# A change to a kernel

A Trainium2 kernel in raw Bass. Each change is traced through the code before it is run; then its result is given, and at the end why.

## The inputs

From the reference program:

~~~python
D_MODEL = 1024
BATCH = 1
SEQ = 1024
DEPTH = 1
DEC_BATCH = 8
DEC_SEQ = 4
PAST_LEN = 2048
PAGE_SIZE = 128
D_MIX = D_MODEL
D_SSM = D_MIX // 2
D_DIFF = D_MIX - D_SSM
P_SSM = 64
H_SSM = D_SSM // P_SSM
N_STATE = 128
SSM_GROUPS = 2
HEADS_PER_GROUP = H_SSM // SSM_GROUPS
CONV_W = 4
CONV_DIM = D_SSM + 2 * SSM_GROUPS * N_STATE
SSD_CHUNK = 128
DH_DIFF = 64
H_DIFF = D_DIFF // (2 * DH_DIFF)
Q_BLOCK = 128
N_BUCKETS = 32
REL_MAX_DIST = 128
N_KEYS = 128
N_EXPERTS = N_KEYS * N_KEYS
PEER_HEADS = 8
PEER_TOPK = 16
D_KEY = 256
PEER_BLOCK = 128
PLE_DIM = 256
IN_COLS = D_SSM + CONV_DIM + H_SSM + 3 * D_DIFF
SPLIT_AT = (D_SSM, D_SSM + CONV_DIM, D_SSM + CONV_DIM + H_SSM,
            D_SSM + CONV_DIM + H_SSM + D_DIFF, D_SSM + CONV_DIM + H_SSM + 2 * D_DIFF)
NEG_INF = -1e30
RMS_EPS = 1e-6
kernel_name = 'hybrid_ssd_diffattn_peer_step'
~~~

The reference program's inputs, by name, type and shape:

~~~text
x_prompt: float32 [1, 1024, 1024]
x_sample: float32 [8, 4, 1024]
cache_k: float32 [1, 160, 128, 4, 2, 64]
cache_v: float32 [1, 160, 128, 4, 128]
state_ssm: float32 [1, 8, 8, 64, 128]
state_conv: float32 [1, 8, 3, 1024]
page_table: int32 [8, 16]
p_prompt: float32 [1, 1, 1024, 256]
p_sample: float32 [1, 8, 4, 256]
g_mix: float32 [1, 1024]
w_in: float32 [1, 1024, 3080]
conv_w: float32 [1, 4, 1024]
conv_b: float32 [1, 1024]
dt_bias: float32 [1, 8]
a_log: float32 [1, 8]
d_skip: float32 [1, 8]
g_ssm_norm: float32 [1, 512]
lam_q1: float32 [1, 64]
lam_k1: float32 [1, 64]
lam_q2: float32 [1, 64]
lam_k2: float32 [1, 64]
g_diff_norm: float32 [1, 128]
rel_bias: float32 [32, 4]
w_out: float32 [1, 1024, 1024]
g_ffn: float32 [1, 1024]
w_query: float32 [1, 1024, 2048]
sub_keys: float32 [1, 2, 128, 128]
expert_u: float32 [1, 16384, 1024]
expert_v: float32 [1, 16384, 1024]
w_ple: float32 [1, 256, 1024]
w_ple_gate: float32 [1, 1024, 1024]
g_ple: float32 [1, 1024]
g_final: float32 [1024]
~~~

## The kernel

This version passes the check below. Parts that the changes do not touch are left out, as marked.

~~~python
import math
from contextlib import ExitStack
import concourse.bass as bass
from concourse import mybir
F32 = mybir.dt.float32
I32 = mybir.dt.int32
U32 = mybir.dt.uint32
ALU = mybir.AluOpType
ACT = mybir.ActivationFunctionType
AX_X = mybir.AxisListType.X
ds = bass.ds
P = 128
D = 1024
KT = D // P
SEQ = 1024
PT = SEQ // P
NT = PT + 1
DEC_B, DEC_S = 8, 4
DEC = DEC_B * DEC_S
REP = P // DEC
D_SSM = 512
HS, PS, NS = 8, 64, 128
G = 2
CONV_W = 4
CONV_DIM = 1024
HD, DH = 4, 64
DV = 512
IN_COLS = 3080
C_Z, C_X, C_DT, C_Q, C_K, C_V = 0, 512, 1536, 1544, 2056, 2568
PAGES, PAGE = 16, 128
PAST = PAGES * PAGE
NEG = -1e30
EPS = 1e-6
LAM_INIT = 0.8 - 0.6 * math.exp(0.0)
X_OFF = PAST + DEC_S - 1
LINE = 3200
FAN = 2 * SEQ - 1
FAN_AT = X_OFF - (SEQ - 1)
KEYS = 128
PH, TOPK = 8, 16
SLOTS = PH * TOPK
PLE = 256
class Stage:
    def __init__(self, nc, ctx, tag):
        self.nc, self.ctx, self.tag, self.sems, self.pool_sems = nc, ctx, tag, {}, []
    def sb(self, name, shape, dt=F32):
        return self.ctx.enter_context(self.nc.sbuf_tensor(f"{self.tag}_{name}", shape, dt))
    def ps(self, name, shape, dt=F32):
        return self.ctx.enter_context(self.nc.psum_tensor(f"{self.tag}_{name}", shape, dt))
    def sem(self, name):
        s = self.ctx.enter_context(self.nc.semaphore(f"{self.tag}_{name}"))
        self.sems[name] = s
        return s
    def pool_sem(self, name):
        s = self.sem(name)
        self.pool_sems.append(s)
        return s
    def end_pass(self):
        nums = [s.num for s in self.sems.values()]
        if self.pool_sems:
            own = [s.num for s in self.pool_sems]
            self.nc.gpsimd.dma_reset(range(min(own), max(own) + 1))
        self.nc.multi_engine_barrier(list(self.nc.engines), sems_to_clear=range(min(nums), max(nums) + 1))
class Tally:
    def __init__(self, eng, sem):
        self.eng, self.sem, self.n = eng, sem, 0
    def did(self, ins):
        self.n += 1
        ins.then_inc(self.sem, 1)
        return self.n
    def settle(self):
        self.eng.wait_ge(self.sem, self.n)
    def step(self, ins):
        self.did(ins)
        self.settle()
        return self.n
def rows_of(vec, n=P):
    return vec.rearrange("(a n) -> a n", a=1).to_broadcast([n, vec.shape[0]])
def spread(vec, n=P):
    flat = vec.flatten()
    return bass.AP(flat.tensor, flat.offset, [[0, n], [1, flat.shape[-1]]])
def wide(ap, shape):
    return ap.unsqueeze(len(ap.shape)).to_broadcast(shape)
class Tables:
# ... lines 85 to 103 left out
    def vector(self, dve):
# ... lines 105 to 112 left out
        for n, (a, w) in enumerate(self.chunks):
            dve.wait_ge(self.line_mm, n + 1)
            v.did(dve.tensor_tensor(self.below[:, a:a + w], self.ps[n % 2][0:HD, 0:w], self.below[:, a:a + w], ALU.add))
    def tensor(self, pe):
        pe.wait_ge(self.v_done, 4)
        for n, (a, w) in enumerate(self.chunks):
# ... lines 119 to 124 left out
def project(nc, t, early):
    with ExitStack() as ctx:
# ... lines 127 to 129 left out
        st = Stage(nc, ctx, "pj")
        w = st.sb("w", [P, KT, IN_COLS])
        g = st.sb("g", [P, D])
        ident = st.sb("ident", [P, P])
        x = st.sb("x", [P, D])
        sq = st.sb("sq", [P, D])
        a = st.sb("a", [P, D])
# ... lines 137 to 157 left out
        def norm_act(act):
# ... lines 159 to 161 left out
            root(act, rs[:], ssq[:], D, eps[:]).then_inc(rooted, 1)
# ... lines 163 to 173 left out
        def take(act, dve=None):
            eng, half = (act, 0) if dve is None else (dve, 1)
            eng.wait_ge(turned, 1)
# ... lines 177 to 180 left out
        with ExitStack() as brief:
            tables = Tables(nc, brief, t, bank[0:2])
            with nc.Block() as block:
# ... lines 184 to 190 left out
                def _(act):
# ... lines 192 to 194 left out
                    for n, (_, c0, cols, _) in enumerate(plan):
# ... lines 196 to 217 left out
        with nc.Fori(0, NT) as i:
            with nc.Block() as block:
                @block.sync
                def _(sp):
                    sp.dma_start(x[:], t["x_all"][ds((i + 1) * P, P), :]).then_inc(x_in, 16)
                    row = ds(i * P, P)
                    sp.wait_ge(out_a, 1)
                    sp.dma_start(t["k_all"][row, :], o_k[:]).then_inc(stored, 16)
                    sp.wait_ge(out_v, 1)
                    sp.dma_start(t["v_all"][row, :], o_v[:]).then_inc(stored, 16)
                    sp.wait_ge(out_a, 2)
                    sp.dma_start(t["qT"][row, :], o_q[:]).then_inc(stored, 16)
                    sp.wait_ge(k_taken, 1)
                    sp.dma_start(t["kT"][row, :], o_kT[:]).then_inc(stored, 16)
                    sp.wait_ge(out_v, 2)
                    sp.dma_start(t["z"][row, :], o_z[:]).then_inc(stored, 16)
# ... lines 234 to 237 left out
                    sp.dma_start(t["dt"][row, :], o_dt[:]).then_inc(stored, 16)
# ... lines 239 to 262 left out
                def _(pe):
                    for n, (name, c0, cols, _) in enumerate(plan):
# ... lines 265 to 293 left out
def ssd(nc, t, sample):
    R, NB = (DEC, DEC_B) if sample else (P, 1)
    HALF = NS * 2
    with ExitStack() as ctx:
        st = Stage(nc, ctx, "ss" if sample else "sp")
# ... lines 299 to 353 left out
        def load(sp, row, i, beside=False):
# ... lines 355 to 365 left out
            sp.dma_start(dt_raw[:], t["dt"][row, :]).then_inc(z_in, 16)
            if beside:
                sp.wait_ge(gate_ready, 1)
            sp.dma_start(z[:], t["z"][row, :]).then_inc(z_in, 16)
# ... lines 370 to 412 left out
        class Inner:
            def __init__(self, beside):
                self.beside = beside
            def after(self, eng, sem, n):
                if self.beside:
                    eng.wait_ge(sem, n)
# ... lines 419 to 516 left out
        class Outer:
            @staticmethod
            def sync(sp, row):
# ... lines 520 to 527 left out
                else:
                    sp.dma_start(t["mix"][row, 0:D_SSM], y[:]).then_inc(stored, 16)
# ... lines 530 to 607 left out
        def outer_block(row):
            with nc.Block() as block:
                @block.sync
                def _(sp):
                    Outer.sync(sp, row)
# ... lines 613 to 681 left out
class Early:
# ... lines 683 to 686 left out
        st = Stage(self.stage.nc, ctx, "eb")
# ... lines 688 to 690 left out
    def fetch(self, eng, t, first, count):
        n_pool = t["cache_v"].shape[0]
        for j in range(count):
            page = eng.value_load(self.pages[0:1, ds(first + j, 1)], min_val=0, max_val=n_pool - 1)
            for dst, src, sem in ((self.kT, t["cache_kT"], self.k_in), (self.val, t["cache_v"], self.v_in)):
                eng.dma_start(dst[:, ds(first + j, 1), :].rearrange("p a n -> p (a n)"),
                              src[ds(page, 1), :, :].rearrange("a p n -> p (a n)")).then_inc(sem, 16)
def attend_prompt(nc, t, early):
    with ExitStack() as ctx:
        lasting = Stage(nc, ctx, "apl")
        rest_in = lasting.sem("rest_in")
        st = Stage(nc, ctx, "ap")
# ... lines 703 to 736 left out
        def load_head(eng, h, sem):
            cols = slice(h * P, (h + 1) * P)
            for dst, src in ((kT, t["kT"]), (qT, t["qT"])):
                eng.dma_start(dst[:, h, :].rearrange("p (j k) -> p j k", k=P),
                              src[0:SEQ, cols].rearrange("(j p) k -> p j k", p=P)).then_inc(sem, 16)
            eng.dma_start(bias[:, h, :], bass.AP(t["fan"].tensor, h * P * FAN + SEQ - 1 - (PT - 1) * P,
                                                 [[FAN - 1, P], [1, SEQ]])).then_inc(sem, 16)
            eng.dma_start(val[:, :, cols], t["v_all"][0:SEQ, cols].rearrange("(j p) e -> p j e", p=P)).then_inc(sem, 16)
# ... lines 745 to 937 left out
def attend_sample(nc, t, early):
    NR, NW = 2 * HD * DEC_S, HD * DEC_S
    NKEY = PAST + DEC_S
    with ExitStack() as ctx:
        st = Stage(nc, ctx, "as")
# ... lines 943 to 984 left out
        def new_keys(eng, b, slot):
            kt = t["kT"][SEQ:SEQ + P, :].rearrange("p (h q) -> p h q", h=HD)
            eng.dma_start(kN[slot][:], kt[:, :, ds(b * DEC_S, DEC_S)]).then_inc(k_in[slot], 16)
        def new_values(eng, b, slot, sem):
            eng.dma_start(vN[slot][:], t["v_all"][ds(SEQ + b * DEC_S, DEC_S), :]).then_inc(sem, 16)
        def fetch_keys(eng, b, slot):
            for p in range(PAGES):
                page = eng.value_load(pages[0:1, ds(b * PAGES + p, 1)], min_val=0, max_val=N_POOL - 1)
                eng.dma_start(kT[slot][:, p, :], k_pool[ds(page, 1), :, :].rearrange("a p n -> p (a n)")).then_inc(
                    k_in[slot], 16)
            new_keys(eng, b, slot)
        def fetch_values(eng, b, slot):
            for p in range(PAGES):
                page = eng.value_load(pages[0:1, ds(b * PAGES + p, 1)], min_val=0, max_val=N_POOL - 1)
                eng.dma_start(val[slot][:, p, :], v_pool[ds(page, 1), :, :].rearrange("a p n -> p (a n)")).then_inc(
                    v_in[slot], 16)
            new_values(eng, b, slot, v_in[slot])
# ... lines 1002 to 1099 left out
                                pe.wait_ge(k_in[0], FETCHED)
                                pe.wait_ge(maxed, 2)
                            make_scores(pe, 1 - j)
                        if j:
                            pe.wait_ge(mix_ready, 1)
                            pe.wait_ge(w_taken, 2)
                        for p in range(PAGES):
                            pe.matmul(p_w[:, p, :], s[j][:, p * PAGE:(p + 1) * PAGE], mix[j][:], start=True, stop=True)
                        pe.matmul(p_w[0:DEC_S, PAGES, :], s[j][:, PAST:], mix[j][:], start=True, stop=True).then_inc(
                            weighed, 1)
                        pe.wait_ge(w_taken, 2 * j + 2)
                        if j:
                            pe.wait_ge(v_in[1], FETCHED)
                            pe.wait_ge(o_taken, 1)
                        for p in range(PAGES):
                            pe.matmul(p_o[:], wT[:, p, :], val[j][:, p, :], start=(p == 0), stop=False)
                        pe.matmul(p_o[:], wT[0:DEC_S, PAGES, :], vN[j][:], start=False, stop=True).then_inc(mixed, 1)
                @block.vector
                def _(dve):
                    v = Tally(dve, v_done)
                    for j in range(ahead):
                        queries(dve, 2 * i + 1 + j, 1 - j)
                    for j in range(2):
                        if j < ahead:
                            if j:
                                dve.wait_ge(weighed, 1)
                            soften(dve, v, 1 - j, j)
                        dve.wait_ge(weighed, j + 1)
                        if j:
                            dve.wait_ge(mixed, 1)
                        dve.tensor_copy(wT[:, 0:PAGES, :], p_w[:, 0:PAGES, :]).then_inc(w_taken, 1)
                        dve.tensor_copy(wT[0:DEC_S, PAGES, :], p_w[0:DEC_S, PAGES, :]).then_inc(w_taken, 1)
                        dve.wait_ge(mixed, j + 1)
                        dve.tensor_copy(o_all[:, ds(2 * i + j, 1), :].rearrange("p a e -> p (a e)"), p_o[:]).then_inc(o_taken, 1)
                @block.scalar
                def _(act):
                    for j in range(ahead):
                        grow(act, 1 - j, j)
                @block.gpsimd
                def _(pool):
                    fetch_values(pool, 2 * i + 1, 1)
                    if not last:
                        pool.wait_ge(mixed, 1)
                        fetch_values(pool, 2 * i + 2, 0)
                        pool.wait_ge(v_in[0], FETCHED)
            st.end_pass()
        with nc.Fori(0, DEC_B // 2 - 1) as i:
            two_sequences(i, False)
        two_sequences(DEC_B // 2 - 1, True)
        with nc.Block() as block:
            @block.scalar
            def _(act):
                act.wait_ge(first, 16)
                for h in range(HD):
                    if h:
                        act.wait_ge(squared, h)
                    act.activation(sq[:], o[:, h, :], ACT.Square, accum_out=ssq[:, h:h + 1]).then_inc(squared, 1)
                act.wait_ge(squared, HD)
                root(act, rs[:], ssq[:], 2 * DH, eps[:DEC]).then_inc(rooted, 1)
            @block.vector
            def _(dve):
                v = Tally(dve, v_done)
                dve.wait_ge(first, 16)
                dve.wait_ge(rooted, 1)
                v.step(dve.reciprocal(rs[:], rs[:]))
                for h in range(HD):
                    dve.scalar_tensor_tensor(out=o[:, h, :], in0=o[:, h, :], scalar=rs[:, h:h + 1], in1=gd[:],
                                             op0=ALU.mult, op1=ALU.mult).then_inc(o_done, 1)
            @block.sync
            def _(sp):
                flat = o[:].rearrange("p h e -> p (h e)")
                for h in range(HD):
                    cols = slice(h * P, (h + 1) * P)
                    sp.dma_start(t["mix"][SEQ:SEQ + DEC, D_SSM + h * P:D_SSM + (h + 1) * P].rearrange(
                        "(b s) e -> s b e", s=DEC_S), o_all[h * DEC_S:(h + 1) * DEC_S, :, cols]).then_inc(consts, 16)
                sp.wait_ge(consts, 16 * HD)
                sp.dma_start(flat, t["mix"][SEQ:SEQ + DEC, D_SSM:]).then_inc(first, 16)
                sp.wait_ge(o_done, HD)
                for r in range(REP):
                    sp.dma_start(t["mix"][SEQ + r * DEC:SEQ + (r + 1) * DEC, D_SSM:], flat).then_inc(stored, 16)
# ... lines 1180 to 1190 stand in the diff
        wq = st.sb("wq", [P, KT, 2 * PH * KEYS])
        keysT = st.sb("keysT", [P, 2, KEYS])
        ident = st.sb("ident", [P, P])
        fold = st.sb("fold", [P, DEC])
        g = st.sb("g", [P, D])
# ... lines 1196 to 1202 stand in the diff
        dots = st.sb("dots", [P, SLOTS])
        act_out = st.sb("act_out", [P, SLOTS])
        coef = st.sb("coef", [P, SLOTS])
        diag = st.sb("diag", [P, DIAGS, P])
        h1_cur = st.sb("h1_cur", [P, D])
        h1 = st.sb("h1", [P, D])
        m = st.sb("m", [P, D])
        aT = st.sb("aT", [P, KT, P])
        ssq, rs = (st.sb(n, [P, 1]) for n in ("ssq", "rs"))
        qT = [st.sb(f"qT{k}", [P, 4, P]) for k in range(2)]
        s = st.sb("s", [P, 4, KEYS])
        s_less = st.sb("s_less", [P, 4, KEYS])
        top = st.sb("top", [P, 4, TOPK])
        top_i = st.sb("top_i", [P, 4, TOPK], U32)
        top_f = st.sb("top_f", [P, 4, TOPK])
        cand = st.sb("cand", [P, 2, TOPK, TOPK])
        cand_less = st.sb("cand_less", [P, 2, TOPK * TOPK])
        best = st.sb("best", [P, 2, TOPK])
        pos = st.sb("pos", [P, 2 * TOPK], U32)
        side_i = st.sb("side_i", [P, 2, 2 * TOPK], U32)
        side = st.sb("side", [P, 2, 2 * TOPK])
        hot = st.sb("hot", [P, 2, 2 * TOPK, TOPK])
        pick = st.sb("pick", [P, 2, 2 * TOPK])
        idx_f = st.sb("idx_f", [P, 2 * TOPK])
        neg = st.sb("neg", [P, 2])
        total = st.sb("total", [P, 2])
        idx_next = st.sb("idx_next", [P, SLOTS], I32)
        gate_next = st.sb("gate_next", [P, SLOTS])
        acc = [st.ps(f"acc{k}", [P, 512]) for k in range(2)]
        pt = [st.ps(f"pt{k}", [P, 512]) for k in range(2)]
        pq = [st.ps(f"pq{k}", [P, 4, P]) for k in range(2)]
        pk = [st.ps(f"pk{k}", [P, 4, KEYS]) for k in range(2)]
        consts, wo_in, v_done, idx_ready, copied, stored = (
            st.sem(n) for n in ("consts", "wo_in", "v_done", "idx_ready", "copied", "stored"))
        wq_in = [st.sem(f"wq_in{n}") for n in range(4)]
        u_used, v_used, gelu_done, coef_ready, diag_ready, folded, h2_ready = (
            st.sem(n) for n in ("u_used", "v_used", "gelu_done", "coef_ready", "diag_ready", "folded", "h2_ready"))
        (x_in, f_turned, f_taken_a, f_taken_v, projected, h1_ready, squared, rooted, m_ready, q_made, q_taken, s_made,
         s_taken, ranked, grown) = (
            st.sem(n) for n in (
                "x_in", "f_turned", "f_taken_a", "f_taken_v", "projected", "h1_ready", "squared", "rooted", "m_ready",
                "q_made", "q_taken", "s_made", "s_taken", "ranked", "grown"))
        came = [st.pool_sem(f"came{k}") for k in range(RING)]
        def pause(steps):
            return (None for _ in range(steps))
        class Front:
            def __init__(self, row):
                self.row = row
            def sync(self, sp):
                sp.dma_start(m[:], t["mix"][self.row, :]).then_inc(x_in, 16)
                sp.dma_start(h1[:], t["x_all"][self.row, :]).then_inc(x_in, 16)
            @staticmethod
            def tensor(pe, first=False):
                def turn():
                    for k in range(KT):
                        mm = pe.transpose(pt[k // 4][:, (k % 4) * P:(k % 4 + 1) * P], m[:, k * P:(k + 1) * P], ident[:])
                    mm.then_inc(f_turned, 1)
                pe.wait_ge(x_in, 32)
                turn()
                yield from pause(4)
                pe.wait_ge(f_taken_a, 1)
                pe.wait_ge(f_taken_v, 1)
                if first:
                    pe.wait_ge(wo_in, 16 * KT)
                for n in range(2):
                    for k in range(KT):
                        mm = pe.matmul(pt[n][:], aT[:, k, :], wo[:, k, n * 512:(n + 1) * 512],
                                       start=(k == 0), stop=(k == KT - 1))
                        if k % 2:
                            if k == KT - 1:
                                mm.then_inc(projected, 1)
                            yield
                yield from pause(7)
                pe.wait_ge(m_ready, 1)
                turn()
                yield from pause(4)
                pe.wait_ge(f_taken_a, 2)
                pe.wait_ge(f_taken_v, 2)
                behind = 0 if first else 1
                for n in range(4 + behind):
# ... lines 1283 to 1306 left out
            def scalar(act):
# ... lines 1308 to 1321 left out
                root(act, rs[:], ssq[:], D, eps[:]).then_inc(rooted, 1)
# ... lines 1323 to 1336 left out
            def vector(dve, v):
# ... lines 1338 to 1359 left out
                                         op1=ALU.mult).then_inc(m_ready, 1)
                yield from pause(4)
                take(2)
                yield from pause(12)
                for n in range(4):
                    dve.wait_ge(s_made, n + 1)
                    dve.tensor_copy(s[:], pk[n % 2][:]).then_inc(s_taken, 1)
                    dve.wait_ge(s_taken, n + 1)
                    for j in range(4):
                        v.did(dve.max(top[:, j, 0:8], s[:, j, :]))
                    yield
                    v.settle()
                    for j in range(4):
                        v.did(dve.match_replace(s_less[:, j, :], top[:, j, 0:8], s[:, j, :], NEG))
                    yield
                    v.settle()
                    for j in range(4):
                        v.did(dve.max(top[:, j, 8:16], s_less[:, j, :]))
                    yield
                    for j in range(4):
                        v.did(dve.max_index(top_i[:, j, 0:8], top[:, j, 0:8], s[:, j, :]))
                    yield
                    v.settle()
                    for j in range(4):
                        v.did(dve.max_index(top_i[:, j, 8:16], top[:, j, 8:16], s_less[:, j, :]))
                    yield
                    for h in range(2):
                        v.did(dve.tensor_tensor(cand[:, h], wide(top[:, 2 * h, :], [P, TOPK, TOPK]),
                                                top[:, 2 * h + 1:2 * h + 2, :].to_broadcast([P, TOPK, TOPK]), ALU.add))
                    yield
                    v.settle()
                    v.did(dve.tensor_copy(top_f[:], top_i[:]))
                    if n:
                        divide(n - 1)
                    flat = [cand[:, h].rearrange("p a b -> p (a b)") for h in range(2)]
                    for h in range(2):
                        v.did(dve.max(best[:, h, 0:8], flat[h]))
                    yield
                    v.settle()
                    for h in range(2):
                        v.did(dve.match_replace(cand_less[:, h, :], best[:, h, 0:8], flat[h], NEG))
                    v.did(dve.tensor_scalar(neg[:], best[:, :, 0], -1.0, None, ALU.mult))
                    yield
                    v.settle()
                    v.did(dve.max(best[:, 0, 8:16], cand_less[:, 0, :]))
                    dve.max(best[:, 1, 8:16], cand_less[:, 1, :]).then_inc(ranked, 1)
                    yield
                    v.settle()
                    dve.wait_ge(ranked, n + 1)
                    for h in range(2):
                        v.did(dve.max_index(pos[:, h * TOPK:h * TOPK + 8], best[:, h, 0:8], flat[h]))
                        v.did(dve.max_index(pos[:, h * TOPK + 8:(h + 1) * TOPK], best[:, h, 8:16], cand_less[:, h, :]))
                    yield
                    v.settle()
                    v.did(dve.tensor_scalar(side_i[:, 0, :], pos[:], 4, None, ALU.logical_shift_right))
                    v.did(dve.tensor_scalar(side_i[:, 1, :], pos[:], TOPK - 1, None, ALU.bitwise_and))
                    v.settle()
                    v.step(dve.tensor_copy(side[:], side_i[:]))
                    for c in range(2):
                        v.did(dve.tensor_tensor(hot[:, c], wide(side[:, c, :], [P, 2 * TOPK, TOPK]),
                                                iota[:].unsqueeze(1).to_broadcast([P, 2 * TOPK, TOPK]), ALU.is_equal))
                    yield
                    v.settle()
                    for c in range(2):
                        for h in range(2):
                            part = hot[:, c, h * TOPK:(h + 1) * TOPK, :]
                            v.did(dve.tensor_tensor(part, part,
                                                    top_f[:, 2 * h + c:2 * h + c + 1, :].to_broadcast([P, TOPK, TOPK]),
                                                    ALU.mult))
                    yield
                    v.settle()
                    v.step(dve.tensor_reduce(pick[:], hot[:], AX_X, ALU.add))
                    yield
                    v.step(dve.scalar_tensor_tensor(out=idx_f[:], in0=pick[:, 0, :], scalar=float(KEYS), in1=pick[:, 1, :],
                                                    op0=ALU.mult, op1=ALU.add))
                    c0 = 2 * n * TOPK
                    v.did(dve.tensor_copy(idx_next[:, c0:c0 + 2 * TOPK], idx_f[:]))
                    yield
                yield from pause(5)
                divide(3)
# ... lines 1440 to 1448 stand in the diff
                        rows, cols = slice(r * DEC, (r + 1) * DEC), slice(2 * r * TOPK, 2 * (r + 1) * TOPK)
                        dve.tensor_copy(idx_cur[rows, 0:2 * TOPK], idx_next[rows, cols]).then_inc(idx_ready, 1)
                        v.did(dve.tensor_copy(gate_cur[rows, 0:2 * TOPK], gate_next[rows, cols]))
                else:
                    dve.tensor_copy(idx_cur[:], idx_next[:]).then_inc(idx_ready, REP)
                    v.did(dve.tensor_copy(gate_cur[:], gate_next[:]))
                dve.tensor_copy(m_cur[:], m[:]).then_inc(copied, 1)
                v.settle()
            def close(self, dve):
                yield
                for n in range(2):
                    part = slice(n * 512, (n + 1) * 512)
                    dve.tensor_tensor(h1_cur[:, part], h1_cur[:, part], acc[n][:], ALU.add).then_inc(h2_ready, 1)
                    yield
                yield from pause(3)
                dve.wait_ge(stored, 16)
                dve.tensor_copy(h1_cur[:], h1[:]).then_inc(copied, 1)
# ... lines 1466 to 1491 stand in the diff
                    if (i - COEF_LAG) % GRP == 0 and 0 <= q < self.slots // GRP:
                        cols = slice(q * GRP, (q + 1) * GRP)
                        dve.wait_ge(gelu_done, q + 1)
                        dve.tensor_tensor(coef[:, cols], act_out[:, cols], gate_cur[:, cols], ALU.mult).then_inc(
                            coef_ready, 1)
                    next(close if i < LAG else front, None)
                for _ in front:
                    pass
            def scalar(self, act, front=iter(())):
                for i in self.steps:
                    if i >= LAG:
                        slot = i - LAG
                        if slot % GRP == 0:
                            act.wait_ge(coef_ready, slot // GRP + 1)
                        if slot >= DIAGS:
                            act.wait_ge(v_used, slot - DIAGS + 1)
                        act.activation(diag[:, slot % DIAGS, :], ident[:], ACT.Copy,
                                       scale=coef[:, slot:slot + 1]).then_inc(diag_ready, 1)
                        next(front, None)
                    if i < self.slots and i % GRP == GRP - 1:
                        cols = slice(i + 1 - GRP, i + 1)
                        act.wait_ge(u_used, i + 1)
                        act.activation(act_out[:, cols], dots[:, cols], ACT.Gelu).then_inc(gelu_done, 1)
                for _ in front:
                    pass
# ... lines 1517 to 1528 stand in the diff
                for _ in front:
                    pass
        front = Front(slice(0, P))
        with nc.Block() as block:
            @block.sync
            def _(sp):
                front.sync(sp)
                sp.wait_ge(consts, 16 * 5)
            @block.gpsimd
            def _(pool):
                pool.iota(iota_i[:], pattern=[[1, TOPK]], base=0, channel_multiplier=0).then_inc(copied, 1)
            @block.scalar
            def _(act):
                act.dma_start(ident[:], t["ident"]).then_inc(consts, 16)
                act.dma_start(g[:], spread(t["g_ffn"])).then_inc(consts, 16)
                act.dma_start(fold[:], t["fold"]).then_inc(consts, 16)
                act.dma_start(keysT[:, 0, :], t["keysT"][:, 0, :]).then_inc(consts, 16)
                act.dma_start(keysT[:, 1, :], t["keysT"][:, 1, :]).then_inc(consts, 16)
                for k in range(KT):
                    act.dma_start(wo[:, k, :], t["w_out"][k * P:(k + 1) * P, :]).then_inc(wo_in, 16)
                for n in range(4):
                    cols = slice(n * 4 * KEYS, (n + 1) * 4 * KEYS)
                    act.dma_start(wq[:, :, cols], t["w_query"].rearrange("(k p) n -> p k n", p=P)[:, :, cols]).then_inc(
                        wq_in[n], 16)
                for _ in front.scalar(act):
                    pass
            @block.vector
            def _(dve):
                v = Tally(dve, v_done)
                v.did(dve.memset(eps[:], EPS))
                v.did(dve.memset(h1_cur[:], 0.0))
                dve.wait_ge(copied, 1)
                v.step(dve.tensor_copy(iota[:], iota_i[:]))
                dve.wait_ge(consts, 16 * 5)
                for _ in front.vector(dve, v):
                    pass
            @block.tensor
            def _(pe):
                pe.wait_ge(consts, 16 * 5)
                for _ in front.tensor(pe, first=True):
                    pass
                for n in range(2):
                    pe.matmul(acc[n][:], ident[:], m[:, n * 512:(n + 1) * 512], start=True, stop=True)
        st.end_pass()
        gather = Gather(SLOTS)
        with nc.Fori(0, NT - 1) as k:
            front = Front(ds((k + 1) * P, P))
            with nc.Block() as block:
                @block.sync
                def _(sp):
                    gather.sync(sp, ds(k * P, P))
                    sp.wait_ge(copied, 2)
                    front.sync(sp)
                    sp.wait_ge(stored, 16)
                @block.gpsimd
                def _(pool):
                    gather.pool(pool)
                @block.scalar
                def _(act):
                    gather.scalar(act, front.scalar(act))
                @block.vector
                def _(dve):
                    v = Tally(dve, v_done)
                    gather.start(dve, v, False)
                    gather.vector(dve, front.vector(dve, v))
                @block.tensor
                def _(pe):
                    gather.tensor(pe, front.tensor(pe))
            st.end_pass()
        last = Gather(2 * TOPK)
        with nc.Block() as block:
            @block.sync
            def _(sp):
                last.sync(sp, slice(SEQ, SEQ + P))
                sp.wait_ge(h2_ready, 4)
                for r in range(2 * REP):
                    at = SEQ + P + r * DEC
                    sp.dma_start(t["h2"][at:at + DEC, :], h1_cur[0:DEC, :]).then_inc(stored, 16)
                sp.wait_ge(stored, 16 * (1 + 2 * REP))
            @block.gpsimd
# ... lines 1609 to 1614 left out
            def _(dve):
# ... lines 1616 to 1618 left out
                dve.wait_ge(v_used, 2 * TOPK)
                for n in range(2):
                    part = slice(n * 512, (n + 1) * 512)
                    dve.tensor_copy(h1[:, part], acc[n][:]).then_inc(h1_ready, 1)
# ... lines 1623 to 1635 left out
def finish(nc, t):
    with ExitStack() as ctx:
# ... lines 1638 to 1640 left out
        st = Stage(nc, ctx, "fi")
        wg = st.sb("wg", [P, KT, D])
        wp = st.sb("wp", [P, PLE // P, D])
        g1 = st.sb("g1", [P, D])
        g2 = st.sb("g2", [P, D])
        ident = st.sb("ident", [P, P])
        eps = st.sb("eps", [P, 1])
        x = st.sb("x", [P, D])
        h = st.sb("h", [P, D])
        a = st.sb("a", [P, D])
# ... lines 1651 to 1653 left out
        sig = st.sb("sig", [P, D])
        sq, sq2 = (st.sb(n, [P, D]) for n in ("sq", "sq2"))
        h3 = st.sb("h3", [P, D])
        y = st.sb("y", [P, D])
# ... lines 1658 to 1665 left out
        def norm_act(act):
# ... lines 1667 to 1669 left out
            root(act, rs[:], ssq[:], D, eps[:]).then_inc(rooted, 1)
# ... lines 1671 to 1688 left out
        with nc.Block() as block:
            @block.sync
            def _(sp):
                sp.dma_start(x[:], t["h2"][P:2 * P, :]).then_inc(x_in, 16)
                sp.dma_start(g1[:], spread(t["g_ple"])).then_inc(consts, 16)
                sp.dma_start(g2[:], spread(t["g_final"])).then_inc(consts, 16)
                sp.dma_start(ident[:], t["ident"]).then_inc(consts, 16)
                w_gate = t["w_ple_gate"].rearrange("(k p) n -> p k n", p=P)
                for n in range(2):
                    part = slice(n * 512, (n + 1) * 512)
                    sp.dma_start(wg[:, :, part], w_gate[:, :, part]).then_inc(gate_in[n], 16)
                    if n == 0:
                        sp.dma_start(wp[:], t["w_ple"].rearrange("(k p) n -> p k n", p=P)).then_inc(ple_in, 16)
# ... lines 1702 to 1718 left out
        def out_act(act):
            act.activation(sq2[:], h3[:], ACT.Square, accum_out=ssq2[:]).then_inc(squared2, 1)
            act.wait_ge(squared2, 1)
            root(act, rs2[:], ssq2[:], D, eps[:]).then_inc(rooted2, 1)
# ... lines 1723 to 1764 left out
                    v = Tally(dve, v_done)
                    out_dve(dve, v)
                    norm_dve(dve)
                    dve.wait_ge(y_ready, 1)
                    for n in range(2):
                        part = slice(n * 512, (n + 1) * 512)
                        dve.wait_ge(sig_ready, n + 1)
                        dve.wait_ge(added, n + 1)
                        v.step(dve.tensor_tensor(sig[:, part], sig[:, part], pp[n][:], ALU.mult))
                        dve.tensor_tensor(h3[:, part], h[:, part], sig[:, part], ALU.add).then_inc(h3_ready, 1)
                    dve.wait_ge(h3_ready, 2)
                    take_dve(dve)
            st.end_pass()
        with nc.Block() as block:
            @block.scalar
            def _(act):
                out_act(act)
            @block.vector
            def _(dve):
                out_dve(dve, Tally(dve, v_done))
            @block.sync
            def _(sp):
                sp.wait_ge(y_ready, 1)
                sp.dma_start(t["y"][NT * P:(NT + 1) * P, :], y[:]).then_inc(stored, 16)
                sp.wait_ge(stored, 16)
        st.end_pass()
        lasting.end_pass()
_SCRATCH = {
    "line": (HD, LINE), "fan": (HD, P, FAN), "qT": (NT * P, DV), "kT": (NT * P, DV), "z": (NT * P, D_SSM),
    "xbc": (CONV_W - 1 + NT * P, CONV_DIM), "xbc_s": (DEC_B, CONV_W - 1 + DEC_S, CONV_DIM), "dt": (NT * P, HS),
    "mix": (NT * P, D), "h2": ((NT + 2) * P, D),
}
_OUTPUTS = {
    "y": ((NT + 1) * P, D), "k_all": (NT * P, DV), "v_all": (NT * P, DV), "ssm_p": (NS, D_SSM),
    "ssm_s": (DEC_B, NS, D_SSM), "conv_p": (CONV_W - 1, CONV_DIM), "conv_s": (DEC_B, CONV_W - 1, CONV_DIM),
}
def program(nc, t):
    with ExitStack() as ctx:
        early = Early(nc, ctx)
        project(nc, t, early)
        ssd(nc, t, sample=False)
        ssd(nc, t, sample=True)
        with ExitStack() as both:
            early.hold(both)
            attend_prompt(nc, t, early)
            attend_sample(nc, t, early)
        early.stage.end_pass()
    experts(nc, t)
    finish(nc, t)
def _constants(np):
    f = np.float32
    low = [b if b <= 16 else math.ceil(16 * 8 ** ((b - 16) / 16)) for b in range(32)]
    seq = np.kron(np.eye(DEC_B, dtype=f), np.ones((DEC_S, DEC_S), f))
    own = np.kron(np.eye(DEC_B, dtype=f), np.ones((DEC_S, 1), f))
    pair = np.eye(HD * DEC_S, dtype=f)
    return {
        "edges": np.array(list(zip(low, low[1:] + [10 ** 9])), f),
        "ident": np.eye(P, dtype=f),
        "cum_p": np.triu(np.ones((P, P), f)), "cum_s": np.triu(seq), "same_s": seq,
        "own_s": own, "own_cols": np.ascontiguousarray(own.T),
        "sel_w": np.concatenate([pair, pair]),
        "sign_w": np.repeat(np.array([[1, 0], [0, -1]], f), HD * DEC_S, axis=0),
        "fold": np.tile(np.eye(DEC, dtype=f), (REP, 1)),
    }
def _layout(np, i):
    def tiled(prompt, sample, width):
        s = sample.reshape(DEC, width)
        return np.concatenate([prompt.reshape(SEQ, width)] + [s] * REP)
    x = tiled(i["x_prompt"], i["x_sample"], D)
    p = tiled(i["p_prompt"], i["p_sample"], PLE)
    n_pool = i["cache_k"].shape[1]
    pages = i["page_table"]
    out = {
        "x_all": np.concatenate([x, x[SEQ:]]),
        "pT": p.reshape(NT, P, PLE // P, P).transpose(0, 3, 2, 1).reshape(NT * P, PLE),
        "cache_kT": i["cache_k"].reshape(n_pool, PAGE, HD, 2 * DH).transpose(0, 3, 2, 1).reshape(n_pool, P, HD * PAGE),
        "cache_v": i["cache_v"].reshape(n_pool, PAGE, DV),
        "ssm_in": i["state_ssm"].reshape(DEC_B, D_SSM, NS).transpose(0, 2, 1),
        "state_conv": i["state_conv"][0],
        "pages": pages.reshape(1, -1),
# ... lines 1845 to 1853 stand in the diff
    import numpy as np
    import concourse.bacc as bacc
    from concourse.bass_utils import run_bass_kernel_spmd
    nc = bacc.Bacc("TRN2", target_bir_lowering=False, num_devices=1)
    data = {**_layout(np, {k: np.asarray(v) for k, v in inputs.items()}), **_constants(np)}
    arrays, t = {}, {}
    for name, a in data.items():
        a = np.ascontiguousarray(a)
        arrays[f"in_{name}"] = a
        t[name] = nc.dram_tensor(f"in_{name}", a.shape, mybir.dt.from_np(a.dtype), kind="ExternalInput").ap()
    for name, shape in _SCRATCH.items():
        t[name] = nc.dram_tensor(f"mid_{name}", shape, F32, kind="Internal").ap()
    for name, shape in _OUTPUTS.items():
        t[name] = nc.dram_tensor(f"out_{name}", shape, F32, kind="ExternalOutput").ap()
    program(nc, t)
    r = run_bass_kernel_spmd(nc, [arrays], core_ids=[0]).results[0]
    y, k, v = r["out_y"][P:], r["out_k_all"], r["out_v_all"]
    s = slice(SEQ, SEQ + DEC)
    ssm_p = r["out_ssm_p"].T.reshape(1, 1, HS, PS, NS)
    ssm_s = r["out_ssm_s"].transpose(0, 2, 1).reshape(1, DEC_B, HS, PS, NS)
    return (y[:SEQ].reshape(1, SEQ, D), y[s].reshape(DEC_B, DEC_S, D),
            k[:SEQ].reshape(1, 1, SEQ, HD, 2, DH), v[:SEQ].reshape(1, 1, SEQ, HD, 2 * DH),
            np.ascontiguousarray(ssm_p), r["out_conv_p"].reshape(1, 1, CONV_W - 1, CONV_DIM),
            k[s].reshape(1, DEC_B, DEC_S, HD, 2, DH), v[s].reshape(1, DEC_B, DEC_S, HD, 2 * DH),
            np.ascontiguousarray(ssm_s), r["out_conv_s"].reshape(1, DEC_B, CONV_W - 1, CONV_DIM))
~~~

## The check

Each version is built for the chip and then run in the instruction-level simulator with its race detector on. The run must end, and the outputs must be finite and agree with the reference within bounds. A version can fail by a data race, a semaphore race, a deadlock, NaN or inf, wrong values, a read of memory that it has not written, or a refusal by the build. The simulator fills memory that was never written with NaN and refuses most reads of bytes that still belong to an earlier tile.

## Change 1, to the kernel above

~~~diff
--- before.py
+++ after.py
@@ -1180,11 +1180,11 @@
                 sp.wait_ge(stored, 16 * REP)
         st.end_pass()
 def experts(nc, t):
-    RING = 15
+    RING = 7
     DIAGS = 8
-    GRP = 4
+    GRP = 2
     COEF_LAG = GRP + 1
-    LAG = GRP + 3
+    LAG = GRP + 2
     with ExitStack() as ctx:
         st = Stage(nc, ctx, "ex")
         wo = st.sb("wo", [P, KT, D])
@@ -1196,7 +1196,7 @@
         eps = st.sb("eps", [P, 1])
         iota_i = st.sb("iota_i", [P, TOPK], I32)
         iota = st.sb("iota", [P, TOPK])
-        ring = st.sb("ring", [P, RING, D])
+        ring = st.sb("ring", [P, RING, 2 * D])
         m_cur = st.sb("m_cur", [P, D])
         idx_cur = st.sb("idx_cur", [P, SLOTS], I32)
         gate_cur = st.sb("gate_cur", [P, SLOTS])
@@ -1440,9 +1440,6 @@
         class Gather:
             def __init__(self, slots):
                 self.slots, self.steps = slots, range(slots + LAG)
-                self.order = [it for i in self.steps
-                              for it in [("u", i)] * (i < slots) + [("v", i - LAG)] * (i >= LAG)]
-                self.at = {it: n for n, it in enumerate(self.order)}
             def start(self, dve, v, sample):
                 if sample:
                     for r in range(REP):
@@ -1466,26 +1463,23 @@
             def sync(self, sp, row):
                 sp.wait_ge(h2_ready, 2)
                 sp.dma_start(t["h2"][row, :], h1_cur[:]).then_inc(stored, 16)
-            def landed(self, eng, it):
-                n = self.at[it]
-                eng.wait_ge(came[n % RING], 16 * (n // RING + 1))
+            def landed(self, eng, slot):
+                eng.wait_ge(came[slot % RING], 16 * (slot // RING + 1))
             def pool(self, pool):
                 pool.wait_ge(idx_ready, REP)
-                for n, (kind, slot) in enumerate(self.order):
-                    if n >= RING:
-                        k0, s0 = self.order[n - RING]
-                        pool.wait_ge(u_used if k0 == "u" else v_used, s0 + 1)
-                    table = t["expert_u"] if kind == "u" else t["expert_v"]
-                    pool.indirect_dma_start(ring[:, n % RING, :], None, table,
+                for slot in range(self.slots):
+                    if slot >= RING:
+                        pool.wait_ge(v_used, slot - RING + 1)
+                    pool.indirect_dma_start(ring[:, slot % RING, :], None, t["expert_uv"],
                                             bass.IndirectOffsetOnAxis(idx_cur[:, slot:slot + 1], 0)).then_inc(
-                        came[n % RING], 16)
+                        came[slot % RING], 16)
             def vector(self, dve, front=iter(())):
                 close = self.close(dve)
                 dve.wait_ge(copied, 1)
                 for i in self.steps:
                     if i < self.slots:
-                        self.landed(dve, ("u", i))
-                        u = ring[:, self.at[("u", i)] % RING, :]
+                        self.landed(dve, i)
+                        u = ring[:, i % RING, 0:D]
                         dve.tensor_tensor_reduce(out=u, in0=u, in1=m_cur[:], scale=1.0, scalar=0.0, op0=ALU.mult,
                                                  op1=ALU.add, accum_out=dots[:, i:i + 1]).then_inc(u_used, 1)
                     q = (i - COEF_LAG) // GRP
@@ -1517,12 +1511,12 @@
             def tensor(self, pe, front=iter(())):
                 for slot in range(self.slots):
                     pe.wait_ge(diag_ready, slot + 1)
-                    self.landed(pe, ("v", slot))
+                    self.landed(pe, slot)
                     if slot == 0:
                         pe.wait_ge(h2_ready, 2)
-                    row = self.at[("v", slot)] % RING
                     for n in range(2):
-                        mm = pe.matmul(acc[n][:], diag[:, slot % DIAGS, :], ring[:, row, n * 512:(n + 1) * 512],
+                        mm = pe.matmul(acc[n][:], diag[:, slot % DIAGS, :],
+                                       ring[:, slot % RING, D + n * 512:D + (n + 1) * 512],
                                        start=(slot == 0), stop=(slot == self.slots - 1))
                     mm.then_inc(v_used, 1)
                     next(front, None)
@@ -1845,9 +1839,10 @@
         "keysT": i["sub_keys"][0].transpose(2, 0, 1),
         "lam": np.stack([i[n][0] for n in ("lam_q1", "lam_k1", "lam_q2", "lam_k2")]),
         "rel_bias": i["rel_bias"], "g_final": i["g_final"],
+        "expert_uv": np.concatenate([i["expert_u"][0], i["expert_v"][0]], axis=1),
     }
     for n in ("g_mix", "w_in", "conv_w", "conv_b", "dt_bias", "a_log", "d_skip", "g_ssm_norm", "g_diff_norm", "w_out",
-              "g_ffn", "w_query", "expert_u", "expert_v", "w_ple", "w_ple_gate", "g_ple"):
+              "g_ffn", "w_query", "w_ple", "w_ple_gate", "g_ple"):
         out[n] = i[n][0]
     return out
 def kernel(**inputs):
~~~

### Trace

1. The diff, hunk by hunk.
 - Constants: `RING` 15 to 7, `GRP` 4 to 2, so `COEF_LAG` 5 to 3. `LAG` goes from `GRP + 3` = 7 to `GRP + 2` = 4. They size `ring` and `came`, and pace the step loops.
 - `ring` goes from `[P, 15, D]` to `[P, 7, 2 * D]`.
 - `Gather.__init__` loses `order` and `at`.
 - `landed` takes a slot and waits on `came[slot % RING]`.
 - `pool` issues one indirect DMA per slot from `t["expert_uv"]`, in its loop waiting only on `v_used`.
 - `vector` reads `ring[:, i % RING, 0:D]`; `tensor` reads the half from `D` on.
 - `_layout` adds `expert_uv` and drops `expert_u` and `expert_v`.

2. Space. The old ring is 15 * 1024 * 4 = 61440 bytes per partition; the new one is 7 * 2048 * 4 = 57344. The stage shrinks by 4096 bytes. `came` has 7 pool semaphores instead of 15. Closed.

3. The new table. `np.concatenate([i["expert_u"][0], i["expert_v"][0]], axis=1)` joins two tables of 16384 rows by 1024 into rows of 2048, u first. The entry is in `data`, so it becomes an `ExternalInput`, reached as `t["expert_uv"]`. One gathered row is 2048 floats, the width of `ring[:, slot % RING, :]`. u at `0:D` and v at `D + n * 512` for n = 0, 1 agree with that layout. An indirect DMA from GpSimd into SBUF is a legal route. No printed line still reads `expert_u` or `expert_v`. Closed.

4. Slot reuse. Can the gather of slot 7 overwrite ring row 0 while VectorE still uses its u half? The pool waits for `v_used >= 1`. That increment comes from PE after `diag_ready >= 1`; ACT issued that diag after `coef_ready >= 1`; VectorE issued that coef after `gelu_done >= 1`; and ACT issued that gelu after `u_used >= 2`. The reduce on slot 0 counts among those two, so it has completed. For a middle trip, slot 60: the pool waits for `v_used >= 54`, covering slot 53. Its group is 26, whose gelu waits for `u_used >= 54`. The last, slot 127, waits for `v_used >= 121`, covering slot 120; group 60 waits for `u_used >= 122`. The dropped `u_used` wait is covered by the chain.

5. Two accesses to one row. VectorE writes its product in place over `ring[:, i % RING, 0:D]`, while PE reads only columns `D` to `2D`. They share no bytes. Both wait for the same arrival value on `came`: slot 0 waits 16 on `came[0]`, slot 7 waits 32, slot 127 (row 1, 127 // 7 = 18) waits 304. The next increment of one `came` follows `v_used` of the former occupant, hence both earlier waits, so only one transfer per semaphore is in flight. The Trainium skill's page on DMA asks for exactly one semaphore per in-flight slot. Closed.

6. Does the ring of 7 starve the pipeline? VectorE at step i needs slot i, which needs `v_used` for slot i - 7. The coef for slot s is issued at step 2 * (s // 2) + 3, at most s + 3. For s = i - 7 that is step i - 4 or earlier. At step 7, slot 0's coef came at step 3. At step 127, slot 120's coef came at step 123. ACT at step i builds the diag for slot i - 4 and needs the coef of VectorE step i - 1 at the latest, which needs a gelu of ACT step i - 3 or before. No cycle in these waits.

7. Tail of the loops. Steps number 128 + 4 = 132. The last coef group, q = 63, is at i = 129, inside the range. For `last`, 32 slots give 36 steps and q = 15 falls at i = 33. Every diag slot gets built: i = 131 gives slot 127. `front` in `vector` gets 132 - 4 = 128 turns, as before with 135 - 7, and is drained afterwards. Closed.

8. The other use of `LAG`: `next(close if i < LAG else front, None)`. How many turns does `close` need? Its body by hand:
 - turn 1: runs to the opening `yield`;
 - turn 2: adds `acc[0]` into `h1_cur`, `h2_ready` = 1;
 - turn 3: adds `acc[1]`, `h2_ready` = 2;
 - turns 4, 5, 6: the three yields of `yield from pause(3)`;
 - turn 7: emits `dve.wait_ge(stored, 16)` and `dve.tensor_copy(h1_cur[:], h1[:]).then_inc(copied, 1)`, then ends.
 With `LAG` = 7, steps 0 to 6 give exactly seven turns. With `LAG` = 4, steps 0 to 3 give four, and the generator stops on the first yield of `pause(3)`.

9. Is `close` finished elsewhere? After the step loop, `vector` has only `for _ in front: pass`. From i = 4 on, every `next` goes to `front`. `close` is local to `vector`, so nothing else can advance it. The wait on `stored` and the copy of `h1` into `h1_cur` are therefore never emitted.

10. Who needs that copy? In the `Fori` block, SP runs `gather.sync`, then `sp.wait_ge(copied, 2)`, then `front.sync(sp)`. The increments of `copied` in this block: `start` emits `dve.tensor_copy(m_cur[:], m[:]).then_inc(copied, 1)`, giving 1. The second was the copy at the end of `close`. `end_pass` clears the semaphore before the block, so the iota's increment from the opening block does not carry over. Some `Front` lines are left out. The printed protocol accounts for 2 with these two increments, and the count 2 is meant to guard `m` and `h1` before they are reloaded.

11. Following the hang on trip k = 0. VectorE adds both acc halves, `h2_ready` reaches 2, and SP stores `h2`; `stored` reaches 16. SP then stops at `copied >= 2` with `copied` = 1. `front.sync` never issues its two loads, so `x_in` stays 0. PE's front stands at `pe.wait_ge(x_in, 32)`, reached on its first `next(front, None)` after slot 0's matmuls. PE thus stops after `v_used` = 1; the pool can gather slot 7 but waits on `v_used >= 2` for slot 8. VectorE and ACT stop behind them, and the block's closing barrier is never met.

12. Does anything fail before that? The stages before `experts` are untouched, and the first `experts` block does not use `Gather`. On trip 0 the emitted accesses up to the stall are ordered as in steps 4 and 5. Without the copy, `h1_cur` would also keep stale sums, a wrong value, but the stall comes first.

13. Weighing. The merged gather, the ring rotation and the new lags for coef and diag hold. Shortening `LAG` to 4 cuts off the tail of `close`, which needs seven turns. The missing increment of `copied` leaves SP waiting on every schedule, in the first trip of the expert loop. The wrong residual ranks second and is not reached. The forecast is a deadlock.

Verdict before the run: it deadlocks (chance of passing: 3 in 100).

### Result

The version deadlocked.

~~~text
DeadlockException: Deadlock detected!
simulate(): machine quiescent with 42 timeline(s) still parked — deadlock:
  core 0 I-5213: parked on SemWait { wait: SyncWait { sync_type: semaphore, id: 254, ant_name: Some("ex_v_used"), wait_mode: sem_ge_imm, wait_value: Some(2), wait_reg: None }, receive_overhead_ns: 8 }
  core 0 I-5705: parked on SemWait { wait: SyncWait { sync_type: semaphore, id: 125, ant_name: Some("ex_f_turned"), wait_mode: sem_ge_imm, wait_value: Some(1), wait_reg: None }, receive_overhead_ns: 8 }
  core 0 I-6191: parked on SemWait { wait: SyncWait { sync_type: semaphore, id: 125, ant_name: Some("ex_f_turned"), wait_mode: sem_ge_imm, wait_value: Some(1), wait_reg: None }, receive_overhead_ns: 7 }
[cut]
~~~

## Trying a fix

Steps 8 to 11 found this: I-5213's `ex_v_used` wait for 2 fits the pool's slot 8, and I-5705 and I-6191 want `ex_f_turned` 1, which PE never gives; the rest is cut. `close` must end within four turns: its `pause(3)` is expendable, keeping `LAG` short.

~~~diff
--- before.py
+++ after.py
@@ -1458,5 +1458,4 @@
                     dve.tensor_tensor(h1_cur[:, part], h1_cur[:, part], acc[n][:], ALU.add).then_inc(h2_ready, 1)
                     yield
-                yield from pause(3)
                 dve.wait_ge(stored, 16)
                 dve.tensor_copy(h1_cur[:], h1[:]).then_inc(copied, 1)
~~~

Turn 4, at step 3, now emits the wait on `stored` and the copy, so `copied` reaches 2 before `front` starts. That wait needs only the two sums and SP's store, so it closes no cycle. The risk is the ring of 7: VectorE's front can run only about four turns ahead of PE's, and some front lines are left out. The printed pauses seem to keep within that, so a pass is likely. Chance of passing: 83 in 100.

The patched version passed the check.

The run confirms that the deadlock is gone and the outputs agree; the patched version was not run on a chip. The patch cures the fault and keeps the whole change, giving up the three steps between the last add and the wait on `stored`. "`close` must end within four turns" holds only while `i < LAG` switches to `front`; running an unfinished `close` to its end before `front` starts would also emit the copy.

## Why change 1 failed

The rule comes from the code: a wait cannot pass when the increments that the program executes add up to less than it counts. A Python generator emits only as far as it is advanced, and `close` was advanced once per step below `LAG`. What protected its last copy was that the old `LAG` equalled its turns, with none to spare and no drain. By the same count a chip would hang as well, though neither version was run on one.

The trace in hindsight. The forecast was right. Steps 8 and 9 decided it, and step 11 foresaw the pool's stand at slot 8. Recounts agree: `16 * (127 // 7 + 1)` = 304, q = 63 at i = 129, and 132 - 4 = 128 turns of `front`.

Step 3 is too wide: `_layout` still reads `i["expert_u"][0]` and `i["expert_v"][0]` to build the joined table; what is gone is their use as separate tables. Step 10 read the count of 2 although some `Front` lines are left out; the deadlock and the pass bear it out. The patched version passes with the merged gather, the ring of 7 and the new lags together. It also removes the second fault of step 12, since the copy into `h1_cur` is emitted at step 3 of the loop, in the fourth turn.

To carry over. When a constant that paces a loop is shortened, or a generator that the loop advances is lengthened, count the turns that each generator advanced by that loop needs to reach its last instruction, and check that a generator cut short is finished before anything that depends on it, above all when its last instruction carries an increment another engine waits for.
